# Transformer block with latent attention, gated pooling branch and output projection

A Trainium2 kernel in Tile, and a series of changes to it. Each change is traced through the code, then its result is given.

The kernel first turns the tokens into modulated features, writes keys, values and queries to DRAM as high and low halves, and prepares the gates and a pooling branch. Attention then runs over 16 blocks of head and query range, two parts each: `scores` multiplies on TensorE into five PSUM banks, VectorE takes the maxima, and ScalarE forms the exponentials. `shuffle` finishes a transpose by DMA, and a second generator, `pv_all`, trails behind with the value products, the row sums in `norm` and the gated result in `finish`. The output projection builds sums of weight blocks in `wo_sums`, takes the first token pair by plain products and the other seven by a seven-product scheme. Tiles share a fixed number of slots per tag ("A", "X" and "O" in PSUM; "B", "M", "T", "U" and "W" in SBUF); tracked accesses and a few `order` edges fix the sequence.

## The inputs

The reference program's inputs, by name, type and shape:

~~~text
x: float32 [1, 2048, 1024]
c: float32 [1, 1024]
ctx: float32 [1, 256, 1024]
c_ctx: float32 [1024]
w_mod: float32 [1, 1024, 3072]
b_mod: float32 [1, 3072]
norm_g: float32 [1, 1024]
w_in: float32 [1, 1024, 1984]
q_lora_g: float32 [1, 256]
w_uq: float32 [1, 256, 768]
kv_lora_g: float32 [1, 128]
w_ukv: float32 [1, 128, 1024]
q_norm_g: float32 [1, 192]
k_norm_g: float32 [1, 192]
w_pool: float32 [1, 4, 128, 128]
pool_scale: float32 [1, 512]
w_out: float32 [1, 1024, 1024]
~~~

## The kernel

This version passes the check below. Parts that the changes do not touch are left out, as marked.

~~~python
from contextlib import ExitStack
import concourse.bass as bass
import concourse.tile as tile
from concourse import mybir
from concourse.masks import make_identity
from concourse._compat import with_exitstack
F32 = mybir.dt.float32
F32R = mybir.dt.float32r
F16 = mybir.dt.float16
AF = mybir.ActivationFunctionType
ALU = mybir.AluOpType
AX = mybir.AxisListType
S, L, D = 2048, 256, 1024
KT = D // 128
H = 4
DN, DR, DV = 128, 64, 128
DQK = DN + DR
QR = 256
NTOK = 448
HB = 256
NKEY = L + S
NJ = NKEY // 128
EPS = 1e-6
SCALE = DQK ** -0.5
KW = 1536
QKG, VG, PG = 2.0 ** 11, 2.0 ** 12, 15.0
LN2 = 0.6931471805599453
BUFS = {"W": 5, "B": 8, "M": 6, "T": 10, "U": 5}
STARTUP = "X0 N0 L0 K0 X1 A0 N1 B0 L1 C0 A1 D0 L2 E0 B1 K1 L3 G0 A2 E1 G1 C1 D1 B2 C2 A3 B3 E2 K2 F0 G2 R0 C3 K3 D2 E3 R1 R2 D3 G3 R3"
KPS = (8, 4, 0, 3)
LO_POOL = ((1, 0), (1, 1))
WLO_POOL = (0, 3)
TOK_ORDER = [(hf, k) for hf in (0, 1, "c", 2, 3, 4, 5, 6, 7) for k in range(2)]
TOK_STEPS = (0, 1, 5, 9, 14, 18, 27, 29, 30, 42, 48, 52, 55, 58, 63, 69, 72, 76)
AT = (0, 0, 2, 4, 6)
X_AT = {0: "c", 11: 2}
PROD_AT = {"c": (3, 3), 2: (16, 1), 4: (35, 3), 6: (54, 1)}
GATE_AT = (25, 3)
KV_AT = 79
Q_AT = 87
ATT_AT = 88
ATT_N = 2
ATT_MAX = 18
LAG = 28
LAG_END, LAG_LAST = 28, 22
K_PF = (3, 5)
WO_AT = (1, 4, 7, 10, 13, 15, 17, 18)
BR_AT = 16
CHUNKS = ((0, 512), (512, 512), (1024, 512), (1536, 512), (2048, 256))
G_A, G_PIN, G_P = 448, 960, 1472
@with_exitstack
def tile_hybrid_block(ctx: ExitStack, tc: tile.TileContext, x, c, cx, c_ctx, w_mod, b_mod, norm_g,
# ... lines 53 to 55 left out
    x, cx, out = x[0], cx[0], out[0]
    w_mod, w_in, w_uq, w_ukv, w_pool, w_out = (w[0] for w in (w_mod, w_in, w_uq, w_ukv, w_pool, w_out))
    b_mod, norm_g, q_lora_g, kv_lora_g = b_mod[0], norm_g[0], q_lora_g[0], kv_lora_g[0]
    q_norm_g, k_norm_g, pool_scale, c = q_norm_g[0], k_norm_g[0], pool_scale[0], c[0]
    cst = ctx.enter_context(tc.tile_pool(name="cst", bufs=1))
    sb = ctx.enter_context(tc.tile_pool(name="sb", bufs=1))
    sm = ctx.enter_context(tc.tile_pool(name="sm", bufs=3))
    ps = ctx.enter_context(tc.tile_pool(name="ps", bufs=1, space=bass.MemoryType.PSUM))
    dr = ctx.enter_context(tc.tile_pool(name="dr", bufs=1, space=bass.MemoryType.DRAM))
    PBUFS = {"A": 5, "X": 2, "O": 1}
    uid = [0]
    def nm(s):
        uid[0] += 1
        return f"{s}{uid[0]}"
    def st(tag, shape, dt=F32):
        return sb.tile([128] + list(shape), dt, tag=tag, bufs=BUFS[tag], name=nm(tag))
    def pt(tag, shape=(512,), dt=F32):
        return ps.tile([128, *shape], dt, tag=tag, bufs=PBUFS[tag], name=nm("p" + tag))
    def small(n, tag):
        return sm.tile([128, n], F32, tag=tag, name=nm(tag))
    def split(src, hi, lo, eng=None):
        a = nc.scalar.activation(out=hi, in_=src, func=AF.Copy)
        (eng or nc.vector).tensor_tensor(out=lo, in0=src, in1=hi if hi.dtype == F16 else hi.bitcast(F32),
                                         op=ALU.subtract)
        return a.ins
    def rsqrt_mean(ssq, n, k, tag, gain=1.0):
        t = small(k, tag + "m")
        nc.vector.tensor_scalar(out=t, in0=ssq, scalar1=1.0 / (n * gain * gain), scalar2=EPS / (gain * gain),
                                op0=ALU.mult, op1=ALU.add)
        r = small(k, tag + "r")
        nc.gpsimd.tensor_tensor(out=r, in0=t, in1=nhalf[:, :k], op=ALU.pow)
        return r
    kd = dr.tile([H, 128, 3, NKEY], F16, name="kd")
    vd = dr.tile([128, NJ, 2, 128], F16, name="vd")
    qd = dr.tile([128, H * 4, 512, 2], F16, name="qd")
    qrd = dr.tile([128, 2 * 4, 512, 2], F16, name="qrd")
    gad = dr.tile([H, 128, S], F32, name="gad")
    brd = dr.tile([2, H, 128, S], F32, name="brd")
    gated = dr.tile([D], F32, name="gated")
    rvd = dr.tile([16, 512], F32, name="rvd")
    ident = cst.tile([128, 128], F32, name="ident")
    make_identity(nc, ident)
    ident16 = cst.tile([128, 128], F16, name="ident16")
    nc.vector.tensor_copy(out=ident16, in_=ident)
    nhalf = cst.tile([128, 8], F32, name="nhalf")
    nc.vector.memset(nhalf, -0.5)
    junk = cst.tile([128, D], mybir.dt.bfloat16, name="junk")
    ones = cst.tile([128, 1], F32, name="ones")
    nc.vector.memset(ones, 1.0)
    queue = []
    def order(a, b, why):
        tc.add_manual_dep(b, a.name, mybir.DependencyInfo(mybir.DependencyClass.NoSync, mybir.DependencyReason.DATA),
                          reason=why)
    def load(out, in_):
        d = nc.sync.dma_start(out=out, in_=in_)
        if queue:
            if queue[-1] is not None:
                order(queue[-1], d.ins, "order of the first loads")
            queue.append(d.ins)
    queue.append(None)
    def to_cols(vecs, name):
        rows = st("T", [128])
        n = 0
        for v in vecs:
            k = v.shape[0] // 128
            load(out=rows[n:n + k, :], in_=v.rearrange("(a b) -> a b", b=128))
            n += k
        p = pt("X")
        nc.tensor.transpose(p[:, :n], rows[0:n, :], ident[0:n, 0:n])
        col = cst.tile([128, n], F32, name=name)
        nc.vector.tensor_copy(out=col, in_=p[:, :n])
        return col
    ccol = to_cols((c, c_ctx), "ccol")
    sc = cst.tile([128, 16], F32, name="sc")
    nc.scalar.activation(out=sc, in_=ccol, func=AF.Silu)
    half_src = {"c": (cx, 0)}
    for i in range(8):
        half_src[i] = (x, i * HB)
    xt = {}
    def load_x(hf):
        src, t0 = half_src[hf]
        t = st("B", [2, D])
        xt[hf] = t
        for k in range(2):
            load(out=t[:, k], in_=src[t0 + k * 128:t0 + (k + 1) * 128, :])
            ssq = small(1, "xs")
            nc.scalar.activation(out=junk, in_=t[:, k], func=AF.Square, accum_out=ssq)
            r = rsqrt_mean(ssq, D, 1, "x")
            nc.vector.tensor_scalar(out=t[:, k], in0=t[:, k], scalar1=r, scalar2=None, op0=ALU.mult)
    FORDER = [(f, g) for g in range(H) for f in (G_PIN, G_P, G_A)]
    wq = []
    def load_w(n):
        f, g = FORDER[n % 12]
        raw = st("M", [KT, 128])
        load(out=raw, in_=w_in[:, f + g * 128:f + (g + 1) * 128].rearrange("(k p) n -> p k n", p=128))
        w = st("B", [2, KT, 128], F32R)
        split(raw, w[:, 0], w[:, 1])
        wq.append(w)
# ... lines 154 to 158 left out
    def load_wtok(kk):
        raw = st("M", [2, NTOK])
        load(out=raw, in_=w_in[kk * 256:(kk + 1) * 256, 0:NTOK].rearrange("(k p) n -> p k n", p=128))
        k0 = kk % 2 * 2
        split(raw, wtok[0][kk // 2][:, k0:k0 + 2, :], wtok[1][kk // 2][:, k0:k0 + 2, :],
              nc.gpsimd if kk in WLO_POOL else None)
    scv = sc.rearrange("p (s k) -> p k s", k=KT)
    modc = cst.tile([128, 4, 4, 2], F32, name="modc")
    ac, shc = cst.tile([128, KT, 2], F32, name="ac"), cst.tile([128, KT, 2], F32, name="shc")
# ... lines 168 to 187 left out
    def tok_mm(p, hf, k, kts):
        hi, lo = hT[hf]
        c0 = QR if hf == "c" else 0
        for kt in kts:
            wh, wl = (w[kt // 4][:, kt % 4, c0:NTOK] for w in wtok)
            for n, (a, b) in enumerate(((hi, wh), (hi, wl), (lo, wh))):
                nc.tensor.matmul(p[:, c0:NTOK], lhsT=a[:, kt, k * 128:(k + 1) * 128], rhs=b,
                                 start=(kt == 0 and n == 0), stop=(kt == KT - 1 and n == 2))
# ... lines 196 to 226 left out
    def mod_cols(b, s, mcv):
        sl = slice(2 * b, 2 * b + 2)
        nc.vector.tensor_tensor(out=modc[:, b, :, s], in0=mcv, in1=modc[:, b, :, s], op=ALU.add)
        nc.vector.scalar_tensor_tensor(out=ac[:, sl, s], in0=modc[:, b, 0:2, s], scalar=1.0, in1=normc[:, sl],
                                       op0=ALU.add, op1=ALU.mult)
        nc.vector.tensor_copy(out=shc[:, sl, s], in_=modc[:, b, 2:4, s])
# ... lines 233 to 260 left out
    def ctx_cols():
        for b in range(4):
            if KPS[b] < KT:
                mc = pt("X")
                for i in range(4):
                    nc.tensor.matmul(mc[:, i:i + 1], lhsT=accx[b // 2][:, b % 2, i * 128:(i + 1) * 128], rhs=ones,
                                     start=True, stop=True)
                mod_cols(b, 1, mc[:, 0:4])
            yield
    def vec_cols(n):
        nonlocal normc, bmc, qlc, kvlc, psc, qkc
        if n:
            col = to_cols((q_lora_g, kv_lora_g, q_norm_g[0:128], k_norm_g[0:128], pool_scale), "col2")
            qlc, kvlc, qkc, psc = col[:, 0:2], col[:, 2:3], col[:, 3:5], col[:, 5:9]
        else:
            col = to_cols((norm_g, b_mod[0:2 * D]), "col")
            normc, bmc = col[:, 0:8], col[:, 8:24]
    def first_tok(b, hf):
        for k in range(2):
            if b == 0:
                tokp[hf, k] = pt("A")
            tok_mm(tokp[hf, k], hf, k, (2 * b, 2 * b + 1))
# ... lines 283 to 315 left out
    edge = cst.tile([128, 4, 16], F32, name="edge")
    nc.sync.dma_start(out=edge, in_=edge_t.partition_broadcast(128))
    gr = cst.tile([128, 2, 2, DR], F32, name="gr")
# ... lines 319 to 331 left out
    gmx = cst.tile([128, 2, 4], F32, name="gmx")
    nc.vector.tensor_reduce(out=gmx, in_=gpm.rearrange("p s (a b) -> p s a b", a=4), op=ALU.max, axis=AX.X)
    gm = cst.tile([128, 8], F32, name="gm")
# ... lines 335 to 345 left out
    gqk = cst.tile([128, 1], F32, name="gqk")
# ... lines 347 to 349 left out
    def prod(hf):
        if hf not in xt:
            load_x(hf)
        t = xt.pop(hf)
        hw = st("W", [2, KT, HB], F32R)
        hT[hf] = (hw[:, 0], hw[:, 1])
        for k2 in range(KT // 2):
            produce(t, hf, k2)
            yield
    def tok(hf, k):
# ... lines 360 to 383 left out
        kr = sm.tile([128, DR], F32, tag="krp", bufs=2, name=nm("kr"))
        if is_c:
            nc.gpsimd.tensor_tensor(out=kr, in0=u[:, 384:448], in1=kg, op=ALU.mult)
        else:
            rq = rsqrt_mean(ssq[:, 0:1], QR, 1, "cq")
            nc.vector.tensor_scalar(out=u[:, 0:256], in0=u[:, 0:256], scalar1=rq, scalar2=None, op0=ALU.mult)
            kr2 = sm.tile([128, DR], F32, tag="krq", bufs=2, name=nm("kr2"))
# ... lines 391 to 408 left out
        nc.vector.scalar_tensor_tensor(out=vp[:, 1], in0=u[:, 256:384], scalar=VG, in1=vp[:, 0],
                                       op0=ALU.mult, op1=ALU.subtract)
        nc.sync.dma_start(out=vd[:, j], in_=vp)
        kp = pt("A")
        for n, (a, w) in enumerate(((lh, 0), (lh, 1), (ll, 0))):
            nc.tensor.matmul(kp, lhsT=a[:, 2, :], rhs=uk[w], start=(n == 0), stop=(n == 2))
        k4 = kp.rearrange("p (h n) -> p h n", h=H)
        sk = small(H, "sk")
        kn = st("T", [H, 128])
        krs = st("U", [H, DR])
        krp = st("U", [H, 2, DR], F16)
        for h in range(H):
            nc.scalar.activation(out=junk[:, 0:128], in_=k4[:, h], func=AF.Square, accum_out=sk[:, h:h + 1])
        nc.vector.tensor_scalar(out=sk, in0=sk, scalar1=ssq[:, 2:3], scalar2=None, op0=ALU.add)
        rk = rsqrt_mean(sk, DQK, H, "k", QKG)
        nc.vector.tensor_tensor(out=kn, in0=k4, in1=rk.unsqueeze(2).broadcast_to([128, H, 128]), op=ALU.mult)
        nc.vector.tensor_tensor(out=krs, in0=kr.unsqueeze(1).broadcast_to([128, H, DR]),
                                in1=rk.unsqueeze(2).broadcast_to([128, H, DR]), op=ALU.mult)
        split(krs, krp[:, :, 0], krp[:, :, 1])
        ksl = slice(j * 128, (j + 1) * 128)
        if not is_c:
# ... lines 430 to 432 left out
            for b in range(2):
                qp = pt("A")
                n = 0
                for i in range(2):
                    for a, w in ((lh, 0), (lh, 1), (ll, 0)):
                        nc.tensor.matmul(qp[:, 0:384], lhsT=a[:, i, :], rhs=uq[w][:, i, b * 384:(b + 1) * 384],
                                         start=(n == 0), stop=(n == 5))
                        n += 1
                nc.scalar.copy(out=qsf[:, b * 384:(b + 1) * 384], in_=qp[:, 0:384])
            for h in range(H):
                nc.scalar.activation(out=junk[:, 0:DQK], in_=qs[:, h, :], func=AF.Square, accum_out=sqq[:, h:h + 1])
            rq = rsqrt_mean(sqq, DQK, H, "q", QKG)
            nc.vector.tensor_tensor(out=qs, in0=qs, in1=rq.unsqueeze(2).broadcast_to([128, H, DQK]), op=ALU.mult)
# ... lines 446 to 456 left out
        yield
        tp = pt("X")
        for h in range(H):
            nc.tensor.transpose(tp[:, h * 128:(h + 1) * 128], kn[:, h, :], ident)
        kh, kl = st("T", [H, 128], F16), st("T", [H, 128], F16)
        khf, klf = kh.rearrange("p h n -> p (h n)"), kl.rearrange("p h n -> p (h n)")
        nc.scalar.activation(out=khf, in_=tp, func=AF.Identity, scale=gqk)
        nc.vector.scalar_tensor_tensor(out=klf, in0=tp, scalar=gqk, in1=khf, op0=ALU.mult, op1=ALU.subtract)
        nc.sync.dma_start(out=kd[:, :, 0, ksl].rearrange("h p n -> p h n"), in_=kh)
        nc.sync.dma_start(out=kd[:, :, 1, ksl].rearrange("h p n -> p h n"), in_=kl)
        tk = pt("X", (H, 128), F16)
        for h in range(H):
            nc.tensor.transpose(tk[:, h], krp[:, h].rearrange("p c d -> p (c d)"), ident16)
        rk3 = st("U", [H, 128], F16)
        nc.vector.tensor_copy(out=rk3, in_=tk)
        nc.sync.dma_start(out=kd[:, :, 2, ksl].rearrange("h p n -> p h n"), in_=rk3)
        if is_c:
            return
        tp = pt("X")
        for h in range(H):
            nc.tensor.transpose(tp[:, h * 128:(h + 1) * 128], qs[:, h, 0:DN], ident)
        qo = st("T", [512, 2], F16)
        split(tp, qo[:, :, 0], qo[:, :, 1])
        nc.sync.dma_start(out=qd[:, :, q0:q0 + 32].rearrange("p b n c -> p b (n c)"),
                          in_=qo.rearrange("p (b n) c -> p b (n c)", n=32))
        tp = pt("X")
        for i in range(2):
            nc.tensor.transpose(tp[:, i * 128:(i + 1) * 128],
                                m1[:, 2 * i:2 * i + 2, :].rearrange("p h n -> p (h n)"), ident)
        qro = st("U", [256, 2], F16)
        split(tp[:, 0:256], qro[:, :, 0], qro[:, :, 1])
        nc.sync.dma_start(out=qrd[:, :, q0:q0 + 32].rearrange("p b n c -> p b (n c)"),
                          in_=qro.rearrange("p (b n) c -> p b (n c)", n=32))
    pinc = cst.tile([128, H, 16], F32, name="pinc")
    nc.vector.memset(pinc, 0.0)
    gpc = cst.tile([128, H, 8], F32, name="gpc")
    nc.vector.memset(gpc, 0.0)
    def feat_mm(n, halves, got):
        if n + 2 < 48:
            load_w(n + 2)
        w = wq.pop(0)
        p = pt("A")
        for i, hf in enumerate(halves):
            hi, lo = hT[hf]
            m = 0
            for kt in range(KT):
                for a, b in ((0, hi), (0, lo), (1, hi)):
                    nc.tensor.matmul(p[:, i * HB:(i + 1) * HB], lhsT=w[:, a, kt, :], rhs=b[:, kt, :],
                                     start=(m == 0), stop=(m == 23))
                    m += 1
            if i == 0:
                yield
        got.append(p)
    def feat(b):
        halves = (2 * b, 2 * b + 1)
        t0 = b * 512
        last = t0 + 512 == S
        o0 = max(t0 - 8, 0)
        o1 = S if last else t0 + 504
        a, e = o0 - t0 + 16, o1 - t0 + 16
        for g in range(H):
# ... lines 518 to 520 left out
            yield from feat_mm(b * 12 + g * 3, halves, got)
            nc.scalar.copy(out=pin[:, 16:528], in_=got.pop())
            if last:
                nc.gpsimd.memset(pin[:, 528:536], 0.0)
            else:
# ... lines 526 to 592 left out
    def run(*gens):
        for g in gens:
            for _ in g:
                pass
# ... lines 597 to 614 left out
    def load_k(h, tiles=(0, 1)):
        for i in tiles:
            n = min(KW, NKEY - i * KW)
            t = st("B", [3, n], F16)
            nc.sync.dma_start(out=t, in_=kd[h, :, :, i * KW:i * KW + n])
            K.setdefault(h, []).append(t)
    wuv = []
    def load_v():
        t = st("B", [NJ, 2, 128], F16)
        nc.sync.dma_start(out=t, in_=vd)
        V.append(t)
        raw, w = st("T", [512]), st("M", [2, 512], F32R)
        nc.sync.dma_start(out=raw.rearrange("p (h n) -> p h n", h=H),
                          in_=w_ukv.rearrange("p (h t n) -> p t h n", h=H, t=2)[:, 1])
        nc.vector.tensor_scalar(out=raw, in0=raw, scalar1=kvlc, scalar2=1.0 / VG, op0=ALU.mult, op1=ALU.mult)
        split(raw, w[:, 0], w[:, 1])
        wuv.append(w)
    def load_q(blk):
        h, qb = blk
        t = st("M", [2, 512, 2], F16)
        r0 = (h % 2) * 64
        nc.sync.dma_start(out=t[:, 0], in_=qd[:, h * 4 + qb])
        for r in (0, 64):
            nc.sync.dma_start(out=t[r:r + 64, 1], in_=qrd[r0:r0 + 64, h // 2 * 4 + qb])
        qop[blk] = t.rearrange("p a (s i x) c -> p a c s i x", s=2, i=2)
    tbuf, pbuf = [], []
    blocks = [(h, qb) for h in range(H) for qb in range(4)]
    NP = 2 * len(blocks)
    TP, RS = {}, {}
    def flat(t):
        return t.rearrange("p a b c d -> p (a b c d)")
    def ksegs(c0, w):
        segs = []
        while w:
            i, o = divmod(c0, KW)
            n = min(w, KW - o)
            segs.append((i, o, n))
            c0, w = c0 + n, w - n
        return segs
    def scores(p, i):
        blk = blocks[p // 2]
        kt, q = K[blk[0]], qop[blk]
        if i == 0:
            if p < 2:
                tbuf.append(st("W", [4, 2, NJ, 32]))
            TP[p] = tbuf[p % 2]
        mx = small(8, "mx")
        sp = []
        for n, (c0, w) in enumerate(CHUNKS):
            b = pt("A" if n < 4 else "X")
            s0 = 0
            for ki, o, sn in ksegs(c0, w):
                for m, (a, c, kc) in enumerate(((0, 0, 0), (0, 0, 1), (0, 1, 0), (1, 0, 2), (1, 1, 2))):
                    nc.tensor.matmul(b[:, s0:s0 + sn], lhsT=q[:, a, c, p % 2, i], rhs=kt[ki][:, kc, o:o + sn],
                                     start=(m == 0), stop=(m == 4))
                s0 += sn
            nc.vector.reduce_max(mx[:, n:n + 1], b[:, :w], axis=AX.X)
            sp.append(b)
            if n < 4:
                yield
        ng = small(1, "nm")
        nc.vector.reduce_max(ng, mx[:, 0:5], axis=AX.X)
        nc.vector.tensor_scalar(out=ng, in0=ng, scalar1=nescale, scalar2=PG * LN2, op0=ALU.mult, op1=ALU.add)
        rs = small(5, f"rs{p % 2}{i}")
        if p == NP - 1:
            for n, (c0, w) in enumerate(CHUNKS):
                nc.scalar.activation(out=flat(TP[p])[:, i * NKEY + c0:i * NKEY + c0 + w], in_=sp[n][:, :w], func=AF.Exp,
                                     bias=ng, scale=escale, accum_out=rs[:, n:n + 1])
            RS.setdefault(p // 2, []).append(rs)
            yield
            return
        for n, (c0, w) in enumerate(CHUNKS):
            e = st("T", [512])
            nc.scalar.activation(out=e[:, :w], in_=sp[n][:, :w], func=AF.Exp, bias=ng, scale=escale,
                                 accum_out=rs[:, n:n + 1])
            j0, j1 = c0 // 128, (c0 + w) // 128
            nc.vector.transpose(TP[p][:, :, i, j0:j1, :].rearrange("p q j b -> p j q b"),
                                e[:, :w].rearrange("p (j q b) -> p j q b", q=4, b=32))
        RS.setdefault(p // 2, []).append(rs)
        yield
    PT, pool_last, pv_done = {}, [], []
    def shuffle(p):
        src = TP.pop(p)
        if p < 3:
            pbuf.append(st("W", [4, 2, NJ, 32]))
        dst = pbuf[p % 3]
        for iq in range(4):
            for jq in range(4):
                last = nc.sync.dma_start(out=dst[32 * jq:32 * jq + 32, iq], in_=src[32 * iq:32 * iq + 32, jq])
        PT[p] = dst
        return last.ins
    O = {}
    def pv_mm(p, o, j2, t):
        for jj in range(2):
            j = 2 * j2 + jj
            for m, (a, c) in enumerate(((0, 0), (1, 0), (0, 1))):
                i = nc.tensor.matmul(o, lhsT=V[0][:, j, a], rhs=t[:, c, jj], start=(j == 0 and m == 0),
                                     stop=(j == NJ - 1 and m == 2))
        pv_done.append(i.ins)
    def out_bank(p):
        if p // 2 not in O:
            O[p // 2] = pt("OX"[p // 2 % 2])
        return O[p // 2][:, (p % 2) * 256:(p % 2) * 256 + 256]
    def pv_last(p):
        o = out_bank(p)
        e = flat(TP.pop(p))
        for j2 in range(NJ // 2):
            b = pt("A")
            bv = b.rearrange("p (j q i b) -> p j q i b", j=2, q=4, i=2)
            for jj in range(2):
                for i in range(2):
                    j0 = i * NKEY + (2 * j2 + jj) * 128
                    nc.tensor.transpose(bv[:, jj, :, i, :], e[:, j0:j0 + 128], ident)
            t = st("M", [2, 2, 8, 32], F16)
            tail.append(split(b.rearrange("p (j x b) -> p j x b", j=2, x=8), t[:, 0], t[:, 1]))
            pv_mm(p, o, j2, t)
            yield
    def pv(p):
        o = out_bank(p)
        src = PT.pop(p).rearrange("p q i j b -> p (q i) j b")
        ts = []
        def halves(j2):
            t = st("M", [2, 2, 8, 32], F16)
            s2 = src[:, :, 2 * j2:2 * j2 + 2, :].rearrange("p x j b -> p j x b")
            a = nc.scalar.activation(out=t[:, 0], in_=s2, func=AF.Copy)
            if p == NP - 2:
                tail.append(a.ins)
            eng = nc.vector if j2 == 4 or (p == NP - 2 and j2 % 2) else nc.gpsimd
            lo = eng.tensor_tensor(out=t[:, 1], in0=s2, in1=t[:, 0], op=ALU.subtract)
            if eng is nc.gpsimd:
                pool_last.append(lo.ins)
            ts.append(t)
        for j2 in range(NJ // 2):
            if j2 == 0:
                halves(0)
                halves(1)
            if j2 + 2 < NJ // 2:
                halves(j2 + 2)
            t = ts.pop(0)
            pv_mm(p, o, j2, t)
            yield
    def norm(n):
        h, qb = blocks[n]
        s4 = small(4, "s4")
        for i in range(4):
            nc.vector.reduce_sum(s4[:, i:i + 1], RS[n][i], axis=AX.X)
        nc.vector.reciprocal(out=s4, in_=s4)
        b = pt("XO"[n % 2])
        nc.tensor.transpose(b[0:4, 0:128], s4, ident)
        rr = sm.tile([4, 128], F32, tag="rr", bufs=2, name=nm("rr"))
        nc.vector.tensor_copy(out=rr, in_=b[0:4, 0:128])
        nc.sync.dma_start(out=rvd[n].rearrange("(s n i r) -> s i n r", s=2, n=4, i=2)[0],
                          in_=rr[0:2].rearrange("i (n r) -> i n r", n=4))
        nc.sync.dma_start(out=rvd[n].rearrange("(s n i r) -> s i n r", s=2, n=4, i=2)[1],
                          in_=rr[2:4].rearrange("i (n r) -> i n r", n=4))
        rb = st("T", [512])
        nc.sync.dma_start(out=rb, in_=rvd[n].partition_broadcast(128))
        ga = st("T", [512])
        nc.sync.dma_start(out=ga, in_=gad[h, :, qb * 512:(qb + 1) * 512])
        return ga, rb
    def gate_norm(ga, rb):
        m = nc.gpsimd.tensor_tensor(out=ga.rearrange("p (r n) -> p r n", n=16),
                                    in0=ga.rearrange("p (r n) -> p r n", n=16),
                                    in1=rb.rearrange("p (n r) -> p r n", n=16), op=ALU.mult)
        order(pool_last[-1], m.ins, "the halves come first")
        return ga
    def latents(n):
        o = O.pop(n)
        ol = [st("T", [512], F32R) for _ in range(2)]
        split(o, *ol)
        return ol, o
    def finish(n, ol, gau):
        h, qb = blocks[n]
        ol, b = ol
        for m, (a, c) in enumerate(((0, 0), (1, 0), (0, 1))):
            i = nc.tensor.matmul(b, lhsT=wuv[0][:, a, h * 128:(h + 1) * 128], rhs=ol[c], start=(m == 0), stop=(m == 2))
            order(pv_done[-1], i.ins, "products of the next block come first")
        br = st("T", [512])
        nc.vector.tensor_tensor(out=br.rearrange("p (r n) -> p r n", n=16),
                                in0=b.rearrange("p (n r) -> p r n", n=16),
                                in1=gau.rearrange("p (r n) -> p r n", n=16), op=ALU.mult)
        nc.sync.dma_start(out=brd[0, h, :, qb * 512:(qb + 1) * 512], in_=br)
    wo, wraw, tail = {}, {}, []
    def load_wo(a, b):
        raw = st("B", [4, 512])
        nc.sync.dma_start(out=raw, in_=w_out[a * 512:(a + 1) * 512, b * 512:(b + 1) * 512]
                          .rearrange("(k p) n -> p k n", p=128))
        wraw[a, b] = raw
    def wo_pair(key, raw, tag):
        if tag == "W":
            w = st("W", [2, 4, 512], F32R)
            wo[key] = (w[:, 0], w[:, 1])
        else:
            wo[key] = (st("B", [4, 512], F32R), st("B", [4, 512], F32R))
        hi, lo = wo[key]
        for k in (0, 2):
            a = nc.scalar.activation(out=hi[:, k:k + 2], in_=raw[:, k:k + 2], func=AF.Copy)
            order(tail[-1], a.ins, "the last block of attention comes first")
            nc.vector.tensor_tensor(out=lo[:, k:k + 2], in0=raw[:, k:k + 2], in1=hi[:, k:k + 2].bitcast(F32),
                                    op=ALU.subtract)
            yield
    def out_weights():
        for a, b in ((0, 0), (0, 1), (1, 0), (1, 1)):
            yield from wo_pair(f"B{a}{b}", wraw[a, b], "W")
    def wo_sums():
        def wo_sum(out, a, b, op):
            for k in (0, 2):
                i = nc.vector.tensor_tensor(out=out[:, k:k + 2], in0=a[:, k:k + 2], in1=b[:, k:k + 2], op=op)
                order(op_last[3], i.ins, "the first operands come first")
        b00, b01, b10, b11 = (wraw.pop((a, b)) for a in range(2) for b in range(2))
        t1, t2 = st("B", [4, 512]), st("B", [4, 512])
        wo_sum(t1, b01, b00, ALU.subtract)
        wo_sum(b01, b11, b01, ALU.subtract)
        yield
        wo_sum(t2, b01, b00, ALU.add)
        yield from wo_pair("T2", t2, "W")
        wo_sum(t2, b10, t2, ALU.subtract)
        yield from wo_pair("T1", t1, "B")
        yield from wo_pair("T3", b01, "B")
        yield from wo_pair("T4", t2, "W")
    def pv_all():
        ol = None
        for p in range(NP - 2):
            if p % 2:
                gr_ = norm(p // 2)
            for k, _ in enumerate(pv(p)):
                if k == 3 and ol:
                    finish(p // 2 - 1, ol, gate_norm(*gaus))
                    ol = None
                yield
            if p % 2:
                ol, gaus = latents(p // 2), gr_
        for k, _ in enumerate(pv_last(NP - 1)):
            if k == 3:
                finish(NP // 2 - 2, ol, gate_norm(*gaus))
                gr_ = norm(NP // 2 - 1)
            yield
        yield from pv(NP - 2)
        finish(NP // 2 - 1, latents(NP // 2 - 1), gate_norm(*gr_))
    PER = 10
    WO_PF = {26: (0, 0), 27: (0, 1), 28: (1, 0), 29: (1, 1)}
    pg = pv_all()
    def attn():
        done = 0
        for p in range(NP):
            if p % 2 == 0 and p // 2 + 1 < len(blocks):
                load_q(blocks[p // 2 + 1])
            gc = p * PER
            h = p // 8 + 1
            for i in range(2):
                for _ in scores(p, i):
                    gc += 1
                    lag = LAG - max(0, min(LAG - LAG_LAST, (gc - LAG_END * PER) / 4))
                    while done < (gc - lag) * 9 / PER:
                        next(pg)
                        done += 1
                    yield
            if p == NP - 1:
                return
            with tc.issue_after(shuffle(p)):
                if h < H and p % 8 in K_PF:
                    load_k(h, (K_PF.index(p % 8),))
                if p in WO_PF:
                    load_wo(*WO_PF[p])
                if p == 30:
                    pairs.append(load_pair(0))
    FORM = ((1, "A00", "B00"), (6, "S2", "T2"), (5, "S1", "T1"), (7, "S3", "T3"), (2, "A01", "B10"),
            (3, "S4", "B11"), (4, "A11", "T4"))
    pairs, op_last = [], []
    def load_pair(t2):
        br, xr = st("B", [8, HB]), st("B", [2, 2, 512])
        nc.sync.dma_start(out=br, in_=brd[:, :, :, t2 * HB:(t2 + 1) * HB].rearrange("a h p n -> p (a h) n"))
        nc.sync.dma_start(out=xr.rearrange("p k n c -> p k (n c)"),
                          in_=x[t2 * HB:(t2 + 1) * HB, :].rearrange("(k p) n -> p k n", p=128))
        return br, xr
    def close(t2, xr, k, n, o, c0=0, c1=512, ops=(ALU.mult, ALU.add)):
        last = t2 == 7 and (k, n) == (1, 0)
        eng = nc.vector if last else nc.gpsimd
        for a, op in zip((g[n], xr[:, k, n]), (ALU.mult, ALU.add)):
            if op in ops:
                eng.tensor_tensor(out=o[:, c0:c1] if op == ALU.mult else xr[:, k, n, c0:c1], in0=o[:, c0:c1],
                                  in1=a[:, c0:c1], op=op)
        r0 = t2 * HB + k * 128
        nc.sync.dma_start(out=out[r0:r0 + 128, n * 512 + c0:n * 512 + c1], in_=xr[:, k, n, c0:c1])
    def products(b, c, w, first, last_, c0=0, c1=512, kts=range(4)):
        for kt in kts:
            for m, (x0, x1) in enumerate(((0, 0), (0, 1), (1, 0))):
                nc.tensor.matmul(b[:, c0:c1], lhsT=c[:, x0, kt, :], rhs=w[x1][:, kt, c0:c1],
                                 start=(first and kt == kts[0] and m == 0), stop=(last_ and kt == kts[-1] and m == 2))
    def operand(src):
        c = st("M", [2, 4, 128], F32R)
        nc.scalar.activation(out=c[:, 0], in_=src, func=AF.Copy)
        op_last.append(nc.vector.tensor_tensor(out=c[:, 1], in0=src, in1=c[:, 0].bitcast(F32), op=ALU.subtract).ins)
        return c
    def blocks_of(br):
        return {f"A{m}{k}": br[:, 4 * k:4 * k + 4, m * 128:(m + 1) * 128] for m in range(2) for k in range(2)}
    def plain_pair(t2, br, xr):
        v = blocks_of(br)
        c = {key: operand(v[key]) for key in ("A00", "A10", "A01", "A11")}
        bank = {}
        yield
        for a in range(2):
            for n in range(2):
                for m in range(2):
                    if a == 0:
                        bank[m, n] = pt("A")
                    products(bank[m, n], c[f"A{m}{a}"], wo[f"B{a}{n}"], a == 0, a == 1)
                    yield
                    if a:
                        o = st("T", [512])
                        nc.vector.tensor_tensor(out=o, in0=bank[m, n], in1=g[n], op=ALU.mult)
                        close(t2, xr, m, n, o, ops=(ALU.add,))
    def sums_of(br):
        v = blocks_of(br)
        for key, a, b, op in (("S1", "A10", "A11", ALU.add), ("S2", "S1", "A00", ALU.subtract),
                              ("S3", "A00", "A10", ALU.subtract), ("S4", "A01", "S2", ALU.subtract)):
            v[key] = v["A10"] if key == "S3" else st("T", [4, 128])
            nc.vector.tensor_tensor(out=v[key], in0=v[a], in1=v[b], op=op)
        return v
    def out_pair(t2, v, xr, early={}):
        def add(b, a, c0=0, c1=512):
            o = st("T", [512])
            nc.vector.tensor_tensor(out=o[:, c0:c1], in0=b[:, c0:c1], in1=a[:, c0:c1], op=ALU.add)
            return o
        for i, a, b in (FORM if t2 > 1 else [FORM[j] for j in (0, 4, 5, 1, 2, 3, 6)]):
            c = early.pop(a, None) or operand(v[a])
            pb = pt("A")
            cols = ((0, 256), (256, 512)) if t2 == 7 and i == 4 else ((0, 512),)
            for c0, c1 in cols:
                products(pb, c, wo[b], True, True, c0, c1)
            if i == 1:
                p1 = st("T", [512])
                nc.scalar.copy(out=p1, in_=pb)
            elif i == 6:
                u = add(pb, p1)
            elif i == 5:
                z = add(pb, u)
                if t2 == 1:
                    close(t2, xr, 0, 1, add(p3, z))
            elif i == 7:
                close(t2, xr, 1, 1, add(pb, z))
                y = add(pb, u)
            elif i == 2:
                close(t2, xr, 0, 0, add(pb, p1))
            elif i == 3:
                p3 = pb
                if t2 > 1:
                    close(t2, xr, 0, 1, add(pb, z))
            else:
                for c0, c1 in cols:
                    close(t2, xr, 1, 0, add(pb, y, c0, c1), c0, c1)
            yield
    queue.clear()
    load_w(1)
    at = attn()
    step = 0
    for b in range(4):
# ... lines 972 to 975 left out
        for _ in feat(b):
            for g in plan.pop(step, ()):
                next(g, None)
            if step in X_AT:
                load_x(X_AT[step])
# ... lines 981 to 986 left out
            if step >= ATT_AT:
                for _ in range(min(ATT_N, ATT_MAX - (step - ATT_AT) * ATT_N)):
                    next(at)
            step += 1
    for _ in at:
# ... lines 992 to 995 left out
    g = [gb[:, 0:512], gb[:, 512:1024]]
    for n, _ in enumerate(pg):
        for _ in range(WO_AT.count(n)):
            next(ow)
        if n == BR_AT:
            first = plain_pair(0, *pairs.pop())
            next(first)
    for _ in ow:
        pass
    sums = wo_sums()
    early = {}
    for n, _ in enumerate(first):
        if n == 0:
            br, xr = load_pair(1)
        if n < 3:
            next(sums, None)
        elif n == 3:
            early["A00"], early["A01"] = (operand(blocks_of(br)[key]) for key in ("A00", "A01"))
            v = sums_of(br)
        elif n == 5:
            early["S4"] = operand(v["S4"])
        else:
            next(sums, None)
    for _ in sums:
        pass
    for t2 in range(1, 8):
        nxt = None
        for n, _ in enumerate(out_pair(t2, v, xr, early)):
            if n == 1 and t2 < 7:
                br, nxr = load_pair(t2 + 1)
            if n == 3 and t2 < 7:
                nv = sums_of(br)
        if t2 < 7:
            v, xr = nv, nxr
_INS = ['x', 'c', 'ctx', 'c_ctx', 'w_mod', 'b_mod', 'norm_g', 'w_in', 'q_lora_g', 'w_uq', 'kv_lora_g',
        'w_ukv', 'q_norm_g', 'k_norm_g', 'w_pool', 'pool_scale', 'w_out']
_TABS = ('rope_t', 'edge_t')
def _shape_tables():
    import numpy as np
    row = np.repeat(np.arange(S // 64, dtype=np.float32), 64)
    colp = np.tile(np.arange(64, dtype=np.float32), S // 64)
    inv = np.float32(10000.0) ** (-np.arange(16, dtype=np.float32) / np.float32(16))
    ar, ak = row[:, None] * inv, colp[:, None] * inv
    ang = np.concatenate([ar, ar, ak, ak], axis=-1).astype(np.float32)
    cos, sin = np.cos(ang).astype(np.float32), np.sin(ang).astype(np.float32)
# ... lines 1041 to 1045 left out
    for g in range(4):
        w = 2 ** (g + 1)
        cnt = np.clip(t - w // 2 + w, 0, S) - np.clip(t - w // 2, 0, S)
        edge[g] = (np.float32(w) / cnt.astype(np.float32)).astype(np.float32)
    return [np.ascontiguousarray(a) for a in (rope, edge.reshape(64))]
def kernel(**inputs):
    import numpy as _np
# ... lines 1053 to 1060 left out
    for name, a in vals:
        arrays[f"in_{name}_dram"] = a
        args.append(nc.dram_tensor(f"in_{name}_dram", a.shape, _mybir.dt.from_np(a.dtype), kind="ExternalInput").ap())
    args.append(nc.dram_tensor("out_0_dram", (1, S, D), F32, kind="ExternalOutput").ap())
    with _tile.TileContext(nc, schedule_with_timeline_sim=True) as tc:
        tile_hybrid_block(tc, *args)
    r = _run(nc, [arrays], core_ids=[0])
    return r.results[0]["out_0_dram"]
~~~

## The check

Each version is built for the chip and then run in the instruction-level simulator with its race detector on. The run must end, and the outputs must be finite and agree with the reference within bounds. A version can fail by a data race (a PSUM bank conflict among them), a semaphore race, a deadlock, NaN or inf, wrong values, a read of memory that it has not written, or a refusal by the build. The simulator fills memory that was never written with NaN and refuses most reads of bytes that still belong to an earlier tile. Tile gives a tile its slot at its first write; tiles of one tag take their slots in the order in which the code first writes them, while other ready work may be reordered; a deadlock over slots is found when the kernel is built.

## Change 1, to the kernel above

~~~diff
--- before.py
+++ after.py
@@ -820,7 +820,7 @@
         def wo_sum(out, a, b, op):
             for k in (0, 2):
                 i = nc.vector.tensor_tensor(out=out[:, k:k + 2], in0=a[:, k:k + 2], in1=b[:, k:k + 2], op=op)
-                order(op_last[3], i.ins, "the first operands come first")
+                order(pool_last[-1], i.ins, "the last block of attention comes first")
         b00, b01, b10, b11 = (wraw.pop((a, b)) for a in range(2) for b in range(2))
         t1, t2 = st("B", [4, 512]), st("B", [4, 512])
         wo_sum(t1, b01, b00, ALU.subtract)
@@ -880,7 +880,7 @@
                     pairs.append(load_pair(0))
     FORM = ((1, "A00", "B00"), (6, "S2", "T2"), (5, "S1", "T1"), (7, "S3", "T3"), (2, "A01", "B10"),
             (3, "S4", "B11"), (4, "A11", "T4"))
-    pairs, op_last = [], []
+    pairs = []
     def load_pair(t2):
         br, xr = st("B", [8, HB]), st("B", [2, 2, 512])
         nc.sync.dma_start(out=br, in_=brd[:, :, :, t2 * HB:(t2 + 1) * HB].rearrange("a h p n -> p (a h) n"))
@@ -903,8 +903,7 @@
                                  start=(first and kt == kts[0] and m == 0), stop=(last_ and kt == kts[-1] and m == 2))
     def operand(src):
         c = st("M", [2, 4, 128], F32R)
-        nc.scalar.activation(out=c[:, 0], in_=src, func=AF.Copy)
-        op_last.append(nc.vector.tensor_tensor(out=c[:, 1], in0=src, in1=c[:, 0].bitcast(F32), op=ALU.subtract).ins)
+        split(src, c[:, 0], c[:, 1])
         return c
     def blocks_of(br):
         return {f"A{m}{k}": br[:, 4 * k:4 * k + 4, m * 128:(m + 1) * 128] for m in range(2) for k in range(2)}
@@ -931,13 +930,13 @@
             v[key] = v["A10"] if key == "S3" else st("T", [4, 128])
             nc.vector.tensor_tensor(out=v[key], in0=v[a], in1=v[b], op=op)
         return v
-    def out_pair(t2, v, xr, early={}):
+    def out_pair(t2, v, xr):
         def add(b, a, c0=0, c1=512):
             o = st("T", [512])
             nc.vector.tensor_tensor(out=o[:, c0:c1], in0=b[:, c0:c1], in1=a[:, c0:c1], op=ALU.add)
             return o
         for i, a, b in (FORM if t2 > 1 else [FORM[j] for j in (0, 4, 5, 1, 2, 3, 6)]):
-            c = early.pop(a, None) or operand(v[a])
+            c = operand(v[a])
             pb = pt("A")
             cols = ((0, 256), (256, 512)) if t2 == 7 and i == 4 else ((0, 512),)
             for c0, c1 in cols:
@@ -1003,24 +1002,15 @@
     for _ in ow:
         pass
     sums = wo_sums()
-    early = {}
-    for n, _ in enumerate(first):
-        if n == 0:
-            br, xr = load_pair(1)
-        if n < 3:
-            next(sums, None)
-        elif n == 3:
-            early["A00"], early["A01"] = (operand(blocks_of(br)[key]) for key in ("A00", "A01"))
-            v = sums_of(br)
-        elif n == 5:
-            early["S4"] = operand(v["S4"])
-        else:
-            next(sums, None)
+    for _ in first:
+        next(sums, None)
+    br, xr = load_pair(1)
+    v = sums_of(br)
     for _ in sums:
         pass
     for t2 in range(1, 8):
         nxt = None
-        for n, _ in enumerate(out_pair(t2, v, xr, early)):
+        for n, _ in enumerate(out_pair(t2, v, xr)):
             if n == 1 and t2 < 7:
                 br, nxr = load_pair(t2 + 1)
             if n == 3 and t2 < 7:
~~~

The change removes `op_last` and `early`, orders `wo_sum` behind `pool_last[-1]`, and moves `load_pair(1)` and `sums_of` after the loop over `first`. Two things are to be checked: whether every "B" tile of `wo_sums` and `load_pair(1)` gets a slot in written order, and whether the `pool_last[-1]` edge in `wo_sum` names an instruction that never depends on those sums.

Tag "B" has eight slots. Ahead of `wo_sums`, `V[0]` and `K[3]` end with attention, and the first pair's `br` ends with the four operands of `plain_pair`; its `xr` and the four `wraw` tiles remain. `wo_sums` writes six tiles: `t1`, `t2`, two for "T1" and two for "T3". The last readers of `b00`, `b10` and `b11` are sums traced before "T1", which leaves `xr`, `b01`, `t1`, `t2` and four halves: eight.

`first` has eight yields left and each steps `sums`, so these six precede `load_pair(1)` in code. Its two tiles can take the slots of `t1`, last read for "T1", and `b01`, last read for "T3".

The loop over `pg` ends before `wo_sums()` is created. The last append to `pool_last` is from `halves(8)` of `pv(NP - 2)`: 8 is even and not 4, so `eng` is `nc.gpsimd`. That subtraction reads a shuffled tile and `t[:, 0]`, and no sum feeds either, so the edge closes no circle.

Verdict: it passes the check.

Result: the version passed the check.

## Change 2, on top of change 1

~~~diff
--- before.py
+++ after.py
@@ -820,7 +820,7 @@
         def wo_sum(out, a, b, op):
             for k in (0, 2):
                 i = nc.vector.tensor_tensor(out=out[:, k:k + 2], in0=a[:, k:k + 2], in1=b[:, k:k + 2], op=op)
-                order(pool_last[-1], i.ins, "the last block of attention comes first")
+                order(op_last[3], i.ins, "the first operands come first")
         b00, b01, b10, b11 = (wraw.pop((a, b)) for a in range(2) for b in range(2))
         t1, t2 = st("B", [4, 512]), st("B", [4, 512])
         wo_sum(t1, b01, b00, ALU.subtract)
@@ -880,7 +880,7 @@
                     pairs.append(load_pair(0))
     FORM = ((1, "A00", "B00"), (6, "S2", "T2"), (5, "S1", "T1"), (7, "S3", "T3"), (2, "A01", "B10"),
             (3, "S4", "B11"), (4, "A11", "T4"))
-    pairs = []
+    pairs, op_last = [], []
     def load_pair(t2):
         br, xr = st("B", [8, HB]), st("B", [2, 2, 512])
         nc.sync.dma_start(out=br, in_=brd[:, :, :, t2 * HB:(t2 + 1) * HB].rearrange("a h p n -> p (a h) n"))
@@ -903,7 +903,8 @@
                                  start=(first and kt == kts[0] and m == 0), stop=(last_ and kt == kts[-1] and m == 2))
     def operand(src):
         c = st("M", [2, 4, 128], F32R)
-        split(src, c[:, 0], c[:, 1])
+        nc.scalar.activation(out=c[:, 0], in_=src, func=AF.Copy)
+        op_last.append(nc.vector.tensor_tensor(out=c[:, 1], in0=src, in1=c[:, 0].bitcast(F32), op=ALU.subtract).ins)
         return c
     def blocks_of(br):
         return {f"A{m}{k}": br[:, 4 * k:4 * k + 4, m * 128:(m + 1) * 128] for m in range(2) for k in range(2)}
@@ -930,13 +931,13 @@
             v[key] = v["A10"] if key == "S3" else st("T", [4, 128])
             nc.vector.tensor_tensor(out=v[key], in0=v[a], in1=v[b], op=op)
         return v
-    def out_pair(t2, v, xr):
+    def out_pair(t2, v, xr, early={}):
         def add(b, a, c0=0, c1=512):
             o = st("T", [512])
             nc.vector.tensor_tensor(out=o[:, c0:c1], in0=b[:, c0:c1], in1=a[:, c0:c1], op=ALU.add)
             return o
         for i, a, b in (FORM if t2 > 1 else [FORM[j] for j in (0, 4, 5, 1, 2, 3, 6)]):
-            c = operand(v[a])
+            c = early.pop(a, None) or operand(v[a])
             pb = pt("A")
             cols = ((0, 256), (256, 512)) if t2 == 7 and i == 4 else ((0, 512),)
             for c0, c1 in cols:
~~~

The change records each operand's subtraction in `op_last`, orders `wo_sum` behind `op_last[3]`, and gives `out_pair` an `early` dictionary that its caller does not pass. Two things are to be checked: whether `op_last` holds four instructions independent of the sums when `wo_sum` first runs, and whether `early.pop(a, None)` yields only an operand of the current pair or none.

`next(first)` at `n == BR_AT` runs `plain_pair` to its first `yield`, past four calls of `operand`, and each call appends one VectorE subtraction. `wo_sums()` is created after the loop over `pg`, so `op_last[3]` exists and is the subtraction for "A11". It reads the `br` of `load_pair(0)` and `c[:, 0]`. When `wuv[0]`, `gb`, the last two halves of `pv(NP - 2)` and two operands hold the six "M" slots, the other two operands can take the slots of those halves, free after the products of `j2 == 7` and `j2 == 8`. No sum feeds any of these, and the edge runs from earlier to later code on one engine.

`out_pair(t2, v, xr)` passes no dictionary, so `early` is the one default `{}` in all seven calls. Its only use is `early.pop(a, None)`, which adds nothing. It returns `None` each time, and `or` calls `operand(v[a])` on the current `v`. The body of `operand` issues what `split` issued for an F32R tile: a ScalarE copy, then a VectorE subtraction of the `bitcast(F32)` view.

Verdict: it passes the check.

Result: the version passed the check.

## Change 3, on top of change 1

~~~diff
--- before.py
+++ after.py
@@ -759,7 +759,7 @@
         for i in range(4):
             nc.vector.reduce_sum(s4[:, i:i + 1], RS[n][i], axis=AX.X)
         nc.vector.reciprocal(out=s4, in_=s4)
-        b = pt("XO"[n % 2])
+        b = pt("X")
         nc.tensor.transpose(b[0:4, 0:128], s4, ident)
         rr = sm.tile([4, 128], F32, tag="rr", bufs=2, name=nm("rr"))
         nc.vector.tensor_copy(out=rr, in_=b[0:4, 0:128])
~~~

The change makes `norm` take its transpose bank from tag "X" for every block instead of alternating "X" and "O". Two things are to be checked: whether an "X" slot becomes free for `norm` while an odd block's output accumulates in the other, and whether the "X" tiles of `scores` and `norm` can be written in code order without waiting on each other's "T" tiles.

For odd n below 15, `out_bank` takes one of the two "X" slots at the first step of `pv(2n)` and keeps it until `finish(n)`, at `k == 3` of the following block. `norm(n)` runs at the start of `pv(2n + 1)` and needs the other slot. The "X" tiles ahead of it there are the fifth chunks of `scores`, released by their maximum and exponential, and the bank of `norm(n - 1)`, released by its copy into `rr`. None of these reads anything from `finish(n)`. For even n the output is in "O", and any odd block before it was finished during `pv(2n)`. Block 15 takes its slot in `pv_last(NP - 1)`, and its `norm` follows at `k == 3`, after every `scores` tile in code.

In `scores`, `if n < 4:` guards the `yield`, so the fifth chunk's "X" bank and its five `e` tiles are traced with no step of `pg` between them. `norm` likewise asks for its bank, `rb` and `ga` in one call. Whichever stands first in code is therefore first on both tags, and waits point only to earlier code. `ga`, `rb`, two `ol` and `br` leave five of the ten "T" slots, and each `e` leaves after its own `nc.vector.transpose`.

Verdict: it passes the check.

Result: the version passed the check.

## Change 4, on top of change 3

~~~diff
--- before.py
+++ after.py
@@ -759,7 +759,7 @@
         for i in range(4):
             nc.vector.reduce_sum(s4[:, i:i + 1], RS[n][i], axis=AX.X)
         nc.vector.reciprocal(out=s4, in_=s4)
-        b = pt("X")
+        b = pt("O")
         nc.tensor.transpose(b[0:4, 0:128], s4, ident)
         rr = sm.tile([4, 128], F32, tag="rr", bufs=2, name=nm("rr"))
         nc.vector.tensor_copy(out=rr, in_=b[0:4, 0:128])
~~~

The change makes `norm` take its transpose bank from tag "O" for every block instead of from tag "X". Two things are to be checked: whether the single "O" slot is released before `norm` of an even block needs it, and whether `finish` can get its `ga` and `rb` without `norm` waiting on that same `finish`.

`PBUFS` gives "O" one slot. For block 0, `out_bank` asks for `pt("OX"[p // 2 % 2])`, which is "O", and the first product of `pv(0)` writes it. `norm(0)` is called at `p == 1`, before `pv(1)`, and its `b = pt("O")` asks for the same slot. The holder is not done after `split(o, *ol)`: `latents` returns `ol, o`, `finish(0)` multiplies into that bank, and the product into `br` reads it. The slot is released only then, at `k == 3` of `pv(2)`.

`finish(0)` receives `gate_norm(*gaus)`, and `gaus` is the `ga` and `rb` that `norm(0)` returned. `rb` is loaded from `rvd[0]`, which is written from `rr`, which is copied out of `b`.

So the transpose in `norm(0)` waits for the "O" slot; the slot waits for the product into `br`; that product waits for `gate_norm`; `gate_norm` waits for `rb`; and `rb` waits for the transpose. With one slot the circle is closed at the first even block.

Verdict: it deadlocks.

Result: the version deadlocked.

~~~text
DeadlockException: Deadlock detected!
Tile pO1309_7247 (needed by I-7248, InstMatmult from kernel.py::763) is waiting for a slot of tag 'O' of pool 'ps' (bufs=1); all of that tag's slots are held by pO1271_7032.
Tile pA1330_7346 (needed by I-7347, InstMatmult from kernel.py::668) is waiting for a slot of tag 'A' of pool 'ps' (bufs=5); all of that tag's slots are held by pA1304_7201, pA1305_7214, pA1306_7227, pA1307_7234, pA1328_7330.
Tile pX1352_7474 (needed by I-7484, InstMatmult from kernel.py::711) is waiting for a slot of tag 'X' of pool 'ps' (bufs=2); all of that tag's slots are held by pX1316_7272, pX1336_7394.
[cut]
~~~

## Change 5, on top of change 3

~~~diff
--- before.py
+++ after.py
@@ -759,7 +759,7 @@
         for i in range(4):
             nc.vector.reduce_sum(s4[:, i:i + 1], RS[n][i], axis=AX.X)
         nc.vector.reciprocal(out=s4, in_=s4)
-        b = pt("X")
+        b = pt("XO"[n % 2])
         nc.tensor.transpose(b[0:4, 0:128], s4, ident)
         rr = sm.tile([4, 128], F32, tag="rr", bufs=2, name=nm("rr"))
         nc.vector.tensor_copy(out=rr, in_=b[0:4, 0:128])
@@ -782,13 +782,12 @@
         o = O.pop(n)
         ol = [st("T", [512], F32R) for _ in range(2)]
         split(o, *ol)
-        return ol, o
+        return ol
     def finish(n, ol, gau):
         h, qb = blocks[n]
-        ol, b = ol
+        b = pt("X")
         for m, (a, c) in enumerate(((0, 0), (1, 0), (0, 1))):
-            i = nc.tensor.matmul(b, lhsT=wuv[0][:, a, h * 128:(h + 1) * 128], rhs=ol[c], start=(m == 0), stop=(m == 2))
-            order(pv_done[-1], i.ins, "products of the next block come first")
+            nc.tensor.matmul(b, lhsT=wuv[0][:, a, h * 128:(h + 1) * 128], rhs=ol[c], start=(m == 0), stop=(m == 2))
         br = st("T", [512])
         nc.vector.tensor_tensor(out=br.rearrange("p (r n) -> p r n", n=16),
                                 in0=b.rearrange("p (n r) -> p r n", n=16),
@@ -847,10 +846,10 @@
         for k, _ in enumerate(pv_last(NP - 1)):
             if k == 3:
                 finish(NP // 2 - 2, ol, gate_norm(*gaus))
-                gr_ = norm(NP // 2 - 1)
-            yield
+            yield
+        gau = gate_norm(*gr_)
         yield from pv(NP - 2)
-        finish(NP // 2 - 1, latents(NP // 2 - 1), gate_norm(*gr_))
+        finish(NP // 2 - 1, latents(NP // 2 - 1), gau)
     PER = 10
     WO_PF = {26: (0, 0), 27: (0, 1), 28: (1, 0), 29: (1, 1)}
     pg = pv_all()
~~~

The change alternates `norm` between "X" and "O", gives `finish` its own "X" bank without an order edge, removes `norm` from the `pv_last` loop, and calls the last `gate_norm` before `pv(NP - 2)`. Two things are to be checked: whether `gr_` holds the last block's `ga` and `rb` at that `gate_norm`, and whether `finish` always gets an "X" slot.

`gr_` is assigned by one line only, `gr_ = norm(p // 2)`, for odd p below `NP - 2`. The last such p is 29, so `gr_` ends as the `ga` and `rb` of block 14, and `ol, gaus = latents(p // 2), gr_` names the same two tiles. At `k == 3`, `gate_norm(*gaus)` multiplies that `ga` by `rb` in place for `finish(14)`. Then `gau = gate_norm(*gr_)` multiplies the same `ga` by the same `rb` once more. `finish` of block 15 gets the gate of columns 1024 to 1535 times the square of block 14's reciprocal sums. `RS[15]` is never summed. `brd[0, 3, :, 1536:2048]` is finite but wrong, and `w_out` spreads it over the outputs of those 512 tokens.

At the second place, `latents` releases the output bank after `split`. One "X" slot may hold the next odd block's output; the other passes from earlier `scores` and `norm` tiles to `finish`, which frees it with `br`. The build ends, and the values are wrong.

Verdict: it gives wrong values.

Result: the version gave wrong values.

~~~text
output 0 (1, 2048, 1024): relative error 1.332e-01 (under 2e-2 is asked for); farthest at (0, 1665, 328): -10.22217082977295 for -36.885807037353516
~~~

## Change 6, to the kernel above

~~~diff
--- before.py
+++ after.py
@@ -844,13 +844,14 @@
                 yield
             if p % 2:
                 ol, gaus = latents(p // 2), gr_
+        gr_ = norm(NP // 2 - 1)
         for k, _ in enumerate(pv_last(NP - 1)):
             if k == 3:
                 finish(NP // 2 - 2, ol, gate_norm(*gaus))
-                gr_ = norm(NP // 2 - 1)
-            yield
+            yield
+        gau = gate_norm(*gr_)
         yield from pv(NP - 2)
-        finish(NP // 2 - 1, latents(NP // 2 - 1), gate_norm(*gr_))
+        finish(NP // 2 - 1, latents(NP // 2 - 1), gau)
     PER = 10
     WO_PF = {26: (0, 0), 27: (0, 1), 28: (1, 0), 29: (1, 1)}
     pg = pv_all()
~~~

The change calls the last `norm` before the `pv_last` loop and the last `gate_norm` before `pv(NP - 2)`. Two things are to be checked: whether `RS[NP // 2 - 1]` is complete when `norm` reads it, and whether `norm` can get its "O" bank and write `rb` and `ga` before `finish(NP // 2 - 2, ...)` has used its bank and written `br`.

Block 15's list receives one `rs` from each of the two calls of `scores` for p 30 and the two for p 31. At the end of `attn`, `gc` is 320 and `lag` 22, so `done` stops at 269, short of the 270 yields of the loop over `range(NP - 2)`. The moved `norm` is traced after `for _ in at:`, with all four present.

"O" has one slot. Block 14 is even and holds it until `finish(14)` has multiplied into it and the product into `br` has read it. `norm(15)` asks for `"XO"[n % 2]`, which is "O", and now stands before `finish(14)` in code. Its `rb` and the `br` of `finish(14)` are both "T" tiles, first written in code order, `rb` first.

The transpose in `norm(15)` waits for the "O" slot; the slot waits for the product into `br`; `br` waits its turn behind `rb`; and `rb` comes through `rvd[15]` and `rr` from that transpose. Free "T" slots do not help. The moved `gate_norm` is no part of this circle.

Verdict: it deadlocks.

Result: the version deadlocked.

~~~text
DeadlockException: Deadlock detected!
Tile pO2455_13620 (needed by I-13621, InstMatmult from kernel.py::763) is waiting for a slot of tag 'O' of pool 'ps' (bufs=1); all of that tag's slots are held by pO2386_13224.
Tile pA2525_14071 (needed by I-14072, InstMatmult from kernel.py::903) is waiting for a slot of tag 'A' of pool 'ps' (bufs=5); all of that tag's slots are held by pA2499_13888, pA2504_13911, pA2506_13929, pA2507_13944, pA2523_14056.
Tile B2528_14090 (needed by I-14092, InstDMACopy from kernel.py::888) is waiting for a slot of tag 'B' of pool 'sb' (bufs=8); all of that tag's slots are held by B2420_13412, B2500_13901, B2501_13902, B2513_13984, B2514_13985, B2519_14041, B2520_14042, B2527_14089.
If the tiles on a line above must be live at the same time, raise bufs= for their tag or give some of them another tag.
[cut]
~~~

## Change 7, on top of change 1

~~~diff
--- before.py
+++ after.py
@@ -782,13 +782,12 @@
         o = O.pop(n)
         ol = [st("T", [512], F32R) for _ in range(2)]
         split(o, *ol)
-        return ol, o
+        return ol
     def finish(n, ol, gau):
         h, qb = blocks[n]
-        ol, b = ol
+        b = pt("X")
         for m, (a, c) in enumerate(((0, 0), (1, 0), (0, 1))):
-            i = nc.tensor.matmul(b, lhsT=wuv[0][:, a, h * 128:(h + 1) * 128], rhs=ol[c], start=(m == 0), stop=(m == 2))
-            order(pv_done[-1], i.ins, "products of the next block come first")
+            nc.tensor.matmul(b, lhsT=wuv[0][:, a, h * 128:(h + 1) * 128], rhs=ol[c], start=(m == 0), stop=(m == 2))
         br = st("T", [512])
         nc.vector.tensor_tensor(out=br.rearrange("p (r n) -> p r n", n=16),
                                 in0=b.rearrange("p (n r) -> p r n", n=16),
~~~

The change makes `finish` multiply into a new "X" bank instead of the block's output bank and drops the edge behind `pv_done[-1]`. Two things are to be checked: whether an "X" slot becomes free for `finish` while `out_bank` and `scores` also hold "X" tiles, and whether the matmuls in `finish` stay correct at any place among the `pv_mm` products.

`latents` now returns only `ol`, so a block's output bank is free once `split(o, *ol)` has read it. For even n, block n + 1 takes one "X" slot at the first step of `pv(2n + 2)` (for n = 14, of `pv_last(NP - 1)`), and `finish(n)` asks at `k == 3` of the same call. The other slot passes through earlier tiles: `norm(n)`, freed by the copy to `rr`, and fifth chunks of `scores`, freed by their exponentials. For odd n, any block n + 1 is in "O". `finish` frees its bank with the product into `br`, whose gate comes from the earlier `norm(n)`, so every wait points back in code.

The three matmuls use `start=(m == 0)` and `stop=(m == 2)` on their own `b`, whose 512 F32 columns fill one 2 KiB bank. The Trainium skill, "PSUM — Partial Sum Buffer", says a group's first matmul clears written-bits only in the bank it writes. Open `pv_mm` sums in another bank keep theirs wherever these matmuls fall, and the tracked accesses to `ol` and `wuv[0]` order the operands.

Verdict: it passes the check.

Result: the version passed the check.
